# A change to a kernel

A Trainium2 kernel in Tile. Each change is traced through the code before it is run; then its result is given, and at the end why.

## The inputs

From the reference program:

~~~python
D_MODEL = 1024
BATCH = 1
SEQ = 512
DEPTH = 2
N_MIXERS = 2
S5_GROUP = 16
S5_GROUPS = D_MODEL // S5_GROUP
S5_STATE = 64
N_HEADS = 16
HEAD_DIM = D_MODEL // N_HEADS
IDX_HEADS = 8
IDX_DIM = 64
TOPK_MAX = 256
Q_BLOCK = 128
ROPE_THETA = 10000.0
D_FF = ((8 * D_MODEL // 3 + 255) // 256) * 256
N_S5 = (DEPTH + 1) // 2
N_DSA = DEPTH // 2
DSA_PROJ = 3 * D_MODEL + IDX_HEADS * IDX_DIM + IDX_DIM + IDX_HEADS
EPS = 1e-6
kernel_name = 'hybrid_s5_dsa_swiglu_trunk'
_drawn_inputs = setup_inputs
def setup_inputs(seed: int = 0) -> dict:
    key = jax.random.key(seed)
    ks = jax.random.split(key, 20)
    f32 = jnp.float32
    nrm = lambda k, shape, s: jax.random.normal(k, shape, f32) * s
    x = jax.random.normal(ks[0], (BATCH, SEQ, D_MODEL), f32)
    n_idx = jnp.arange(S5_STATE, dtype=f32)
    s5_lambda_re = -0.5 + nrm(ks[1], (N_S5, S5_GROUPS, S5_STATE), 0.01)
    s5_lambda_im = math.pi * n_idx[None, None, :] + nrm(ks[2], (N_S5, S5_GROUPS, S5_STATE), 0.01)
    s5_log_dt = jax.random.uniform(ks[3], (N_S5, S5_GROUPS), f32, math.log(1e-3), math.log(1e-1))
    s5_b_re = nrm(ks[4], (N_S5, S5_GROUPS, S5_STATE, S5_GROUP), (2 * S5_GROUP) ** -0.5)
    s5_b_im = nrm(ks[5], (N_S5, S5_GROUPS, S5_STATE, S5_GROUP), (2 * S5_GROUP) ** -0.5)
    s5_c_re = nrm(ks[6], (N_S5, S5_GROUPS, S5_GROUP, S5_STATE), (2 * S5_STATE) ** -0.5)
    s5_c_im = nrm(ks[7], (N_S5, S5_GROUPS, S5_GROUP, S5_STATE), (2 * S5_STATE) ** -0.5)
    s5_d = nrm(ks[8], (N_S5, D_MODEL), 1.0)
    s5_w_glu = nrm(ks[9], (N_S5, D_MODEL, 2 * D_MODEL), D_MODEL ** -0.5)
    dsa_w_in = nrm(ks[10], (N_DSA, D_MODEL, DSA_PROJ), D_MODEL ** -0.5)
    dsa_q_norm = 1.0 + nrm(ks[11], (N_DSA, HEAD_DIM), 0.02)
    dsa_k_norm = 1.0 + nrm(ks[12], (N_DSA, HEAD_DIM), 0.02)
    dsa_w_o = nrm(ks[13], (N_DSA, D_MODEL, D_MODEL), D_MODEL ** -0.5)
    ffn_w_gate_up = nrm(ks[14], (DEPTH, D_MODEL, 2 * D_FF), D_MODEL ** -0.5)
    ffn_w_down = nrm(ks[15], (DEPTH, D_FF, D_MODEL), D_FF ** -0.5)
    norm_mix = 1.0 + nrm(ks[16], (DEPTH, D_MODEL), 0.02)
    norm_ffn = 1.0 + nrm(ks[17], (DEPTH, D_MODEL), 0.02)
    return {'x': x, 's5_lambda_re': s5_lambda_re, 's5_lambda_im': s5_lambda_im, 's5_log_dt': s5_log_dt,
            's5_b_re': s5_b_re, 's5_b_im': s5_b_im, 's5_c_re': s5_c_re, 's5_c_im': s5_c_im,
            's5_d': s5_d, 's5_w_glu': s5_w_glu, 'dsa_w_in': dsa_w_in, 'dsa_q_norm': dsa_q_norm,
            'dsa_k_norm': dsa_k_norm, 'dsa_w_o': dsa_w_o, 'ffn_w_gate_up': ffn_w_gate_up,
            'ffn_w_down': ffn_w_down, 'norm_mix': norm_mix, 'norm_ffn': norm_ffn}
def setup_inputs(seed=0):
    import zlib
    import numpy as np
    out = dict(_drawn_inputs(seed))
    spreads = {}
    factors = {'s5_lambda_re': 8.0, 'dsa_q_norm': 8.0, 'dsa_k_norm': 8.0, 'norm_mix': 2.902}
    for name, (base, spread) in spreads.items():
        noise = np.random.default_rng([zlib.crc32(name.encode()), seed]).standard_normal(out[name].shape)
        drawn = base * np.exp(spread * noise) if base else spread * noise
        out[name] = jnp.asarray(drawn.astype(out[name].dtype))
    for name, factor in factors.items():
        out[name] = (out[name] * factor).astype(out[name].dtype)
    return out
~~~

## The kernel

This version passes the check below. Parts that the changes do not touch are left out, as marked.

~~~python
from contextlib import ExitStack
import numpy as np
import concourse.bass as bass
import concourse.tile as tile
from concourse import mybir
from concourse.masks import make_identity
from concourse._compat import with_exitstack
F32 = mybir.dt.float32
F32R = mybir.dt.float32r
BF16 = mybir.dt.bfloat16
I32 = mybir.dt.int32
AF = mybir.ActivationFunctionType
ALU = mybir.AluOpType
AX = mybir.AxisListType
PSUM = bass.MemoryType.PSUM
P = 128
D = 1024
S = 512
KT = D // P
FF = 2816
FT = FF // P
EPS = 1e-6
TB = S // P
G = 64
H16 = 16
SP = 64
GP = G // 2
T8 = 8
NCH = S // T8
UN = 8
UGP = GP // UN
GLU_BLOCKS = (0, 0, 4, 4, 2, 2, 2, 2)
ROUND = 12582912.0
# ... lines 34 to 36 left out
EXPC = (1.9875691500e-4, 1.3981999507e-3, 8.3334519073e-3, 4.1665795894e-2, 1.6666665459e-1, 5.0000001201e-1)
TWO_PI = 0.6366197723675814
PIO2 = (1.5703125, 4.837512969970703125e-4, 7.549789948768648e-8)
SINC = (-1.9515295891e-4, 8.3321608736e-3, -1.6666654611e-1)
COSC = (2.443315711809948e-5, -1.388731625493765e-3, 4.166664568298827e-2)
NH = 16
HD = 64
IH = 8
TOPK = 128
FILL = -1.0e30
GONE = -3.0e38
NEG = 2.0**100
NA = 15
NB = 4
def rope_consts():
    inv = (10000.0 ** (-np.arange(0, HD, 2) / HD)).astype(np.float32)
    ang = np.arange(S, dtype=np.float32)[:, None] * inv[None, :]
    cos = np.cos(ang).astype(np.float32)
    sin = np.sin(ang).astype(np.float32)
    return np.concatenate([cos, cos, -sin, sin], axis=1)
class Small:
    def __init__(self, eng, pool, shape, tag):
        self.eng, self.pool, self.shape, self.tag, self.n = eng, pool, list(shape), tag, 0
    def new(self, dt=F32):
        self.n += 1
        return self.pool.tile(self.shape, dt, name=f"{self.tag}{self.n}")
    def tt(self, a, b, op, out=None):
        out = self.new() if out is None else out
        self.eng.tensor_tensor(out, a, b, op=op)
        return out
    def mul(self, a, b, out=None):
        return self.tt(a, b, ALU.mult, out)
    def add(self, a, b, out=None):
        return self.tt(a, b, ALU.add, out)
    def sub(self, a, b, out=None):
        return self.tt(a, b, ALU.subtract, out)
    def ts(self, a, s1, s2, op0, op1=None, out=None):
        out = self.new() if out is None else out
        if op1 is None:
            self.eng.tensor_scalar(out, a, s1, None, op0=op0)
        else:
            self.eng.tensor_scalar(out, a, s1, s2, op0=op0, op1=op1)
        return out
    def stt(self, a, s, b, op0, op1, out=None):
        out = self.new() if out is None else out
        self.eng.scalar_tensor_tensor(out, a, s, b, op0=op0, op1=op1)
        return out
    def exp(self, x, out=None):
        x = self.ts(x, -87.0, 88.0, ALU.max, ALU.min)
        n = self.ts(x, LOG2E, ROUND, ALU.mult, ALU.add)
        self.ts(n, -ROUND, None, ALU.add, out=n)
        r = self.stt(n, -LN2_HI, x, ALU.mult, ALU.add, x)
        self.stt(n, -LN2_LO, r, ALU.mult, ALU.add, r)
        ni = self.new(I32)
        self.eng.tensor_scalar(ni, n, 8388608.0, 127.0 * 8388608.0, op0=ALU.mult, op1=ALU.add)
        q = self.ts(r, EXPC[0], None, ALU.mult, out=n)
        for cf in EXPC[1:] + (1.0,):
            self.stt(q, cf, r, ALU.add, ALU.mult, q)
        return self.stt(q, 1.0, ni.bitcast(F32), ALU.add, ALU.mult, out)
    def cos_sin(self, th):
# ... lines 97 to 114 left out
        self.ts(k, 1.0, None, ALU.add, out=k)
# ... lines 116 to 123 left out
        return self.sub(c, t, c), self.add(s2, t2, s2)
    def cmul(self, ar, ai, br, bi, outr, outi, tmp):
        t1, t2, t3, t4 = tmp
        self.mul(ar, br, t1)
        self.mul(ai, bi, t2)
        self.mul(ar, bi, t3)
        self.mul(ai, br, t4)
        return self.sub(t1, t2, outr), self.add(t3, t4, outi)
class Trunk:
    def __init__(self, tc, ctx):
        self.tc, self.nc = tc, tc.nc
        nc = tc.nc
        self.cp = ctx.enter_context(tc.tile_pool(name="const", bufs=1))
        self.xp = ctx.enter_context(tc.tile_pool(name="xp", bufs=1))
        self.hp = ctx.enter_context(tc.tile_pool(name="hp", bufs=1))
        self.wp = ctx.enter_context(tc.tile_pool(name="wp", bufs=3))
        self.ap = ctx.enter_context(tc.tile_pool(name="ap", bufs=1))
        self.tp = ctx.enter_context(tc.tile_pool(name="tp", bufs=2))
        self.pp = ctx.enter_context(tc.tile_pool(name="pp", bufs=4, space=PSUM))
        self.ident = self.cp.tile([P, P], F32, name="ident")
        make_identity(nc, self.ident)
        self.ones = self.cp.tile([P, P], F32, name="ones")
        nc.vector.memset(self.ones, 1.0)
        self.mean = self.cp.tile([P, 1], F32, name="mean")
        nc.vector.memset(self.mean, 1.0 / D)
        self.mhalf = self.cp.tile([P, 8], F32, name="mhalf")
# ... lines 150 to 152 left out
    def slot(self, tag, shape, name, dt=F32):
        return self.ap.tile(shape, dt, name=name, tag=tag)
    def scratch(self, k, shape, name, dt=F32):
        return self.xp.tile(shape, dt, name=name, tag=f"x{k}")
    def hslot(self, k, shape, name, dt=F32):
        return self.hp.tile(shape, dt, name=name, tag=f"h{k}")
    def tmp(self, tag, name=None):
        bufs = dict(A=2, B=2, ssq=1)[tag]
        return self.tp.tile([P, S], F32, name=name or tag, tag=tag, bufs=bufs)
    def acc(self, which=None):
        if which is None:
            self.turn = 1 - self.turn
            which = self.turn
        return self.pp.tile([P, S], F32, name=f"acc{which}", bufs=2)
    def tr(self):
        return self.pp.tile([P, S], F32, name="tr", bufs=2)
    def lg(self):
        return self.pp.tile([P, S], F32, name="lg", bufs=2)
    def wblock(self, src, nk, cols, lo_engine=None):
        nc = self.nc
        raw_t = self.wp.tile([P, KT * P], F32, name="w_raw", bufs=2)
        hi_t = self.wp.tile([P, KT * P], F32R, name="w_hi", bufs=3)
        lo_t = self.wp.tile([P, KT * P], F32R, name="w_lo", bufs=3)
# ... lines 176 to 184 left out
    def mm3(self, out, whi, wlo, xx, start, stop):
        mm = self.nc.tensor.matmul
        mm(out, lhsT=whi, rhs=xx[:, 0], start=start, stop=False)
        mm(out, lhsT=whi, rhs=xx[:, 1], start=False, stop=False)
        mm(out, lhsT=wlo, rhs=xx[:, 0], start=False, stop=stop)
    def norm_split(self, gain):
        nc = self.nc
        h = []
        ssq = self.tmp("ssq")
        for k in range(KT):
            hk = self.hslot(k, [P, 2, S], f"h{k}", F32R)
            nc.scalar.activation(hk[:, 0], self.x[k], AF.Copy, scale=gain[:, k : k + 1])
            nc.vector.scalar_tensor_tensor(
                hk[:, 1], self.x[k], gain[:, k : k + 1], hk[:, 0], op0=ALU.mult, op1=ALU.subtract)
            if k == 0:
                nc.scalar.activation(ssq, self.x[k], AF.Square)
            else:
                sq = self.tmp("A", "sq")
                nc.scalar.activation(sq, self.x[k], AF.Square)
                nc.vector.tensor_tensor(ssq, ssq, sq, op=ALU.add)
            h.append(hk)
        pr = self.tr()
        for t in range(TB):
            nc.tensor.matmul(pr[:, t : t + 1], lhsT=ssq[:, t * P : (t + 1) * P], rhs=self.mean, start=True, stop=True)
        ms = self.cp.tile([P, TB], F32, name="ms")
        nc.vector.tensor_scalar(ms, pr[:, :TB], EPS, None, op0=ALU.add)
        rt = self.cp.tile([P, TB], F32, name="rt")
        nc.gpsimd.tensor_tensor(rt, ms, self.mhalf[:, :TB], op=ALU.pow)
        return h, rt
    def rinv_bcast(self, rt):
        nc = self.nc
        diag = self.tmp("A", "diag")
        for t in range(TB):
            nc.vector.tensor_scalar(diag[:, t * P : (t + 1) * P], self.ident, rt[:, t : t + 1], None, op0=ALU.mult)
        pb = self.tr()
        nc.tensor.matmul(pb, lhsT=self.ones, rhs=diag, start=True, stop=True)
        rinv = self.tmp("ssq", "rinv")
        nc.vector.tensor_copy(rinv, pb)
        return rinv
    def ffn(self, gain, w_gu, w_dn):
# ... lines 225 to 235 left out
        for f in range(FT):
            ps = []
            for off in (0, FF):
# ... lines 239 to 242 left out
                ps.append(pt)
            g = self.tmp("A", "g")
            nc.vector.tensor_tensor(g, ps[0], rinv, op=ALU.mult)
            nc.scalar.activation(g, g, AF.Silu)
            u = self.tmp("B", "u")
            nc.vector.tensor_tensor(u, ps[1], rinv, op=ALU.mult)
            nc.vector.tensor_tensor(u, u, g, op=ALU.mult)
            if a[f][0] == "a":
                t = self.slot(f"a{f}", [P, 2, S], f"f{f}", F32R)
            else:
                _, i, j = a[f]
                if i not in big:
                    big[i] = self.slot(f"b{i}", [P, 2, 2, S], f"fb{i}", F32R)
                t = big[i][:, j]
            nc.scalar.activation(t[:, 0], u, AF.Copy)
            nc.vector.tensor_tensor(t[:, 1], u, t[:, 0], op=ALU.subtract)
            at.append(t)
        for d in range(KT):
# ... lines 261 to 269 left out
    def s5(self, gain_row, x_ap, lre, lim, ldt, b_re, b_im, c_re, c_im, d_ap, w_glu):
        nc = self.nc
        V, PL, AC, PE = nc.vector, nc.gpsimd, nc.scalar, nc.tensor
        ident = self.ident
        tc = self.tc
        wg = w_glu.rearrange("(k p) f -> p k f", p=P)
        st = ExitStack()
        sp = st.enter_context(tc.tile_pool(name="s5s", bufs=1, side="right"))
        U = [self.hslot(i, [P, 16, NCH], f"U{i}") for i in range(4)]
        def Ug(g):
            return U[g // 16][:, g % 16]
        hB = self.hslot(4, [P, 2, GP, H16], "hB")
        hC = self.hslot(5, [P, 2, GP, H16], "hC")
        Br, Bd, Bs = hB[:, 0], hB[:, 1], hC[:, 0]
        pst = [hC[:, 1].rearrange("p g h -> p (g h)").rearrange("p (k g) -> p k g", k=T8),
               self.tmp("ssq", "psti").rearrange("p (k g) -> p k g", k=T8)]
        Cst = self.hslot(6, [P, G, H16], "Cst")
        Csw = sp.tile([P, G, H16], F32, name="Csw")
        Dd = self.hslot(7, [P, D], "Dd")
        pwr = sp.tile([P, 9, GP], F32, name="pwr")
        pwi = sp.tile([P, 9, GP], F32, name="pwi")
        qr = sp.tile([P, T8, GP], F32, name="qr")
        qi = sp.tile([P, T8, GP], F32, name="qi")
        qs = sp.tile([P, T8, GP], F32, name="qs")
        ephr = sp.tile([P, 6, GP], F32, name="ephr")
        ephi = sp.tile([P, 6, 2, GP], F32, name="ephi")
        r8 = sp.tile([P, GP], F32, name="r8")
        lam = sp.tile([GP, 2, P], F32, name="lam")
        nc.sync.dma_start(out=lam[:, 0], in_=lre.rearrange("(gp g2) p -> gp (g2 p)", g2=2))
        nc.sync.dma_start(out=lam[:, 1], in_=lim.rearrange("(gp g2) p -> gp (g2 p)", g2=2))
        ldt2 = sp.tile([GP, 2], F32, name="ldt2")
        nc.sync.dma_start(out=ldt2, in_=ldt.rearrange("(gp g2) -> gp g2", g2=2))
        bst = []
        for i, a in enumerate((b_re, b_im)):
            t = self.slot(f"b{i}", [GP, P, H16], f"braw{i}")
            nc.sync.dma_start(out=t, in_=a.rearrange("(gp g2) p h -> gp (g2 p) h", g2=2))
            bst.append(t)
        xc = []
        xv = x_ap.rearrange("(c j) d -> c j d", j=T8)
        for j in range(T8):
            t = self.slot(f"a{j}", [NCH, D], f"xc{j}")
            nc.sync.dma_start(out=t, in_=xv[:, j])
            xc.append(t)
        gb = self.slot("a12", [P, GP, 2, H16], "gb")
        nc.sync.dma_start(out=gb.rearrange("p a b c -> p (a b c)"),
                          in_=gain_row.rearrange("(o d) -> o d", o=1).to_broadcast([P, D]))
        craw = self.slot("b2", [P, 8, 3, SP], "craw")
        for i, a in ((0, c_re), (1, c_im), (2, c_re)):
            nc.sync.dma_start(out=craw[:, :, i], in_=a.rearrange("g h p -> (g h) p").rearrange("(q r) p -> r q p", q=8))
        nc.sync.dma_start(out=Dd, in_=d_ap.rearrange("(o d) -> o d", o=1).to_broadcast([P, D]))
        sgn = sp.tile([P, 1], F32, name="sgn")
        V.memset(sgn[:SP], 1.0)
        V.memset(sgn[SP:], -1.0)
        ldb = sp.tile([GP, 2, SP], F32, name="ldb")
        V.tensor_copy(ldb, ldt2.unsqueeze(2).to_broadcast([GP, 2, SP]))
        pp = self.tr()
        PE.transpose(pp[:, 0:GP], lam[:, 0], ident[:GP, :GP])
        PE.transpose(pp[:, GP : 2 * GP], lam[:, 1], ident[:GP, :GP])
        PE.transpose(pp[:, 2 * GP : 3 * GP], ldb.rearrange("p a b -> p (a b)"), ident[:GP, :GP])
        prm = sp.tile([P, 3, GP], F32, name="prm")
        V.tensor_copy(prm.rearrange("p a b -> p (a b)"), pp[:, : 3 * GP])
        sm = Small(V, sp, [P, GP], "sm")
        cm = [sm.new() for _ in range(4)]
        lr, li = prm[:, 0], prm[:, 1]
        dt = sm.exp(prm[:, 2])
        er = sm.exp(sm.mul(lr, dt))
        co, si = sm.cos_sin(sm.mul(li, dt))
        V.memset(pwr[:, 0], 1.0)
        V.memset(pwi[:, 0], 0.0)
        ar = sm.mul(er, co, pwr[:, 1])
        ai = sm.mul(er, si, pwi[:, 1])
        den = sm.mul(lr, lr, cm[0])
        d2 = sm.mul(li, li, cm[1])
        a1 = sm.ts(ar, -1.0, None, ALU.add)
        rd = sm.add(den, d2, cm[2])
        V.reciprocal(rd, rd)
        fr = sm.mul(a1, lr)
        t1 = sm.mul(ai, li, cm[0])
        fi = sm.mul(ai, lr)
        t2 = sm.mul(a1, li, cm[1])
        sm.add(fr, t1, fr)
        sm.sub(fi, t2, fi)
        sm.mul(fr, rd, fr)
        sm.mul(fi, rd, fi)
        pwt = self.scratch(3, [P, 4, 4, GP], "pwt")
        for k0, n in ((1, 1), (2, 2), (4, 4)):
            sc = Small(V, sp, [P, n, GP], f"pw{n}_")
            tmp = [pwt[:, i, :n] for i in range(4)]
            mr = pwr[:, k0].unsqueeze(1).to_broadcast([P, n, GP])
            mi = pwi[:, k0].unsqueeze(1).to_broadcast([P, n, GP])
            sc.cmul(pwr[:, 1 : 1 + n], pwi[:, 1 : 1 + n], mr, mi,
                    pwr[:, k0 + 1 : k0 + 1 + n], pwi[:, k0 + 1 : k0 + 1 + n], tmp)
        sc = Small(V, sp, [P, T8, GP], "qf")
        qt = self.scratch(4, [P, 2, T8, GP], "qt")
        q3 = self.scratch(3, [P, 2, T8, GP], "q3")
        sc.cmul(pwr[:, 0:T8], pwi[:, 0:T8], fr.unsqueeze(1).to_broadcast([P, T8, GP]),
                fi.unsqueeze(1).to_broadcast([P, T8, GP]), qr, qi, [qt[:, 0], qt[:, 1], qs, q3[:, 0]])
        V.tensor_tensor(qs, qr, qi, op=ALU.add)
        bi = self.scratch(2, [P, GP, H16], "bi")
        for i, t in ((0, Br), (1, bi)):
            pb = self.tr()
            for h in range(H16):
                PE.transpose(pb[:, h * GP : (h + 1) * GP], bst[i][:, :, h], ident[:GP, :GP])
            for g2 in range(2):
                hs = slice(g2 * SP, (g2 + 1) * SP)
                V.tensor_tensor(t[hs], pb[hs].rearrange("p (h g) -> p g h", h=H16), gb[hs, :, g2], op=ALU.mult)
        V.tensor_tensor(Bs, Br, bi, op=ALU.add)
        V.tensor_tensor(Bd, bi, Br, op=ALU.subtract)
        e = er
        for i in range(3):
            e = sm.mul(e, e, r8 if i == 2 else e)
        sg = Small(PL, sp, [P, GP], "sg")
        cg = [sg.new() for _ in range(4)]
        for i in range(3):
            co, si = sg.cmul(co, si, co, si, ephr[:, 0] if i == 2 else co, ephi[:, 0, 1] if i == 2 else si, cg)
        for i in range(1, 6):
            sg.cmul(ephr[:, i - 1], ephi[:, i - 1, 1], ephr[:, i - 1], ephi[:, i - 1, 1], ephr[:, i], ephi[:, i, 1], cg)
        PL.tensor_scalar(ephi[:, :, 0], ephi[:, :, 1], -1.0, None, op0=ALU.mult)
        for q in range(0, 8, 4):
            for i, t in ((0, Cst), (1, Csw)):
                pc = self.tr()
                for k in range(4):
                    PE.transpose(pc[:, k * P : (k + 1) * P], craw[:, q + k, i : i + 2].rearrange("p a b -> p (a b)"), ident)
                AC.activation(t[:, q * 8 : (q + 4) * 8].rearrange("p g h -> p (g h)"), pc, AF.Copy, scale=sgn)
        for i in range(2):
            for g2 in range(2):
                src = slice(g2 * SP, (g2 + 1) * SP)
                dst = slice(i * SP, (i + 1) * SP)
                AC.activation(pst[0][dst, :, g2::2], pwr[src, 1 : 1 + T8], AF.Copy)
                AC.activation(pst[1][dst, :, g2::2], pwi[src, 1 : 1 + T8], AF.Copy, scale=(-1.0, 1.0)[i])
        V.tensor_tensor(Dd, Dd, gb.rearrange("p a b c -> p (a b c)"), op=ALU.mult)
        dv = Dd.rearrange("p (g h) -> p g h", h=H16)
        PL.affine_select(out=dv, in_=dv, compare_op=ALU.is_equal, fill=0.0, base=-(P - H16),
                         pattern=[[0, G], [-1, H16]], channel_multiplier=1)
        ss = sp.tile([NCH, T8], F32, name="ss")
        for j in range(T8):
            junk = self.slot("a14", [NCH, D], "junk")
            AC.activation(junk, xc[j], AF.Square, accum_out=ss[:, j : j + 1])
        V.tensor_scalar(ss, ss, 1.0 / D, EPS, op0=ALU.mult, op1=ALU.add)
        rj = sp.tile([NCH, T8], F32, name="rj")
        PL.tensor_tensor(rj, ss, self.mhalf[:NCH, :T8], op=ALU.pow)
        def tokens(q):
            xn = self.slot(("b0", "b1")[q % 2], [NCH, 8, T8, H16], "xn")
            for j in range(T8):
                i_ = xc[j][:, q * P : (q + 1) * P].rearrange("p (g h) -> p g h", h=H16)
                if j % 4:
                    AC.activation(xn[:, :, j], i_, AF.Copy, scale=rj[:, j : j + 1])
                else:
                    V.tensor_scalar(xn[:, :, j], i_, rj[:, j : j + 1], None, op0=ALU.mult)
            pu = self.tr()
            for g in range(8):
                PE.transpose(pu[:, g * NCH : (g + 1) * NCH], xn[:, g].rearrange("p j h -> p (j h)"), ident[:NCH, :NCH])
            AC.activation(U[q // 2][:, (q % 2) * 8 : (q % 2 + 1) * 8].rearrange("p g c -> p (g c)"), pu, AF.Copy)
        NG = UGP * 2 * H16
        MM = []
        CZ = []
        for i in range(2):
            m = self.slot(f"a{10 + i}", [P, T8, NG], f"M{i}")
            PL.memset(m, 0.0)
            MM.append(m)
            cz = sp.tile([P, 2, UGP, 2, H16], F32, name=f"Cz{i}")
            PL.memset(cz, 0.0)
            CZ.append(cz)
        RT = self.scratch(7, [P, 2, UGP, NCH], "RT")
        PL.memset(RT, 0.0)
        y = []
        sh4 = [P, UGP, T8, H16]
        def unit_tables(u):
            gs = slice(u * UGP, (u + 1) * UGP)
            def pw(t):
                return t[:, ::-1, gs].rearrange("p k g -> p g k").unsqueeze(3).to_broadcast(sh4)
            def tb(t):
                return t[:, gs].unsqueeze(2).to_broadcast(sh4)
            W = self.slot(f"a{8 + u % 2}", [P, 2, UGP, T8, H16], "W")
            k1 = self.scratch(0, sh4, "k1")
            k2 = self.scratch(1, sh4, "k2")
            V.tensor_tensor(k1, tb(Br), pw(qs), op=ALU.mult)
            V.tensor_tensor(k2, tb(Bs), pw(qi), op=ALU.mult)
            V.tensor_tensor(W[:, 0], k1, k2, op=ALU.subtract)
            V.tensor_tensor(k2, tb(Bd), pw(qr), op=ALU.mult)
            V.tensor_tensor(W[:, 1], k1, k2, op=ALU.add)
            WT = self.slot("a12", [P, 2, UGP, P], "WT")
            for i in range(2):
                pt = self.tr()
                for j in range(UGP):
                    PE.transpose(pt[:, j * P : (j + 1) * P], W[:, i, j].rearrange("p s h -> p (s h)"), ident)
                AC.activation(WT[:, i].rearrange("p a b -> p (a b)"), pt, AF.Copy)
            cz = CZ[u % 2]
            for i in range(2):
                for g2 in range(2):
                    AC.activation(cz[g2 * SP : (g2 + 1) * SP, i, :, g2],
                                  Cst[i * SP : (i + 1) * SP, u * 8 + g2 : u * 8 + 8 : 2], AF.Copy)
            pk = self.tr()
            for j in range(UGP):
                o = pk[:, j * 2 * H16 : (j + 1) * 2 * H16]
                for i in range(2):
                    PE.matmul(o, lhsT=W[:, i, j].rearrange("p s h -> p (s h)"),
                              rhs=cz[:, i, j].rearrange("p a b -> p (a b)"), start=i == 0, stop=i == 1)
            Kd = sp.tile([P, NG], F32, name="Kd", bufs=2)
            V.tensor_tensor(Kd, pk[:, :NG], Dd[:, u * NG : (u + 1) * NG], op=ALU.add)
            M = MM[u % 2]
            for i in range(T8):
                nc.sync.dma_start(out=M[0 : (i + 1) * H16, i], in_=Kd[(T8 - 1 - i) * H16 : P])
            E = self.tp.tile([P, 2, UGP, NCH], F32, name="E", tag="A")
            ES = self.tp.tile([P, 2, UGP, NCH], F32, name="ES", tag="B")
            PL.memset(E[:, 0, :, 0:1], 1.0)
            PL.memset(E[:, 1, :, 0:1], 0.0)
            for i in range(6):
                n = 1 << i
                sh = [P, 2, UGP, n]
                e1t = sp.tile([P, 2, UGP, NCH // 2], F32, name="e1")
                e2t = sp.tile([P, 2, UGP, NCH // 2], F32, name="e2")
                e1, e2 = e1t[:, :, :, :n], e2t[:, :, :, :n]
                mr = ephr[:, i, gs].unsqueeze(1).unsqueeze(3).to_broadcast(sh)
                mi = ephi[:, i, :, gs].unsqueeze(3).to_broadcast(sh)
                PL.tensor_tensor(e1, E[:, :, :, :n], mr, op=ALU.mult)
                PL.tensor_tensor(e2, E[:, ::-1, :, :n], mi, op=ALU.mult)
                PL.tensor_tensor(E[:, :, :, n : 2 * n], e1, e2, op=ALU.add)
            AC.activation(ES[:, 0], E[:, 1], AF.Copy)
            AC.activation(ES[:, 1], E[:, 1], AF.Copy, scale=-1.0)
            AC.activation(RT[:, u % 2, :, 1:], r8[:, gs].unsqueeze(2).to_broadcast([P, UGP, NCH - 1]), AF.Copy)
            return WT, M, E, ES
        def unit_scan(u, WT, M, E, ES):
            ps = self.lg()
            S4 = ps.rearrange("p (i g c) -> p i g c", i=2, g=UGP)
            for i in range(2):
                for j in range(UGP):
                    for g2 in range(2):
                        hs = slice(g2 * SP, (g2 + 1) * SP)
                        PE.matmul(S4[hs, i, j], lhsT=WT[:, i, j, hs], rhs=Ug((u * UGP + j) * 2 + g2),
                                  start=True, stop=True)
            sh = [P, 2, UGP, NCH]
            z1 = self.scratch(2, sh, "z1")
            z2 = self.scratch(3, sh, "z2")
            z = self.scratch(4, sh, "z")
            Eb = E[:, 0:1].to_broadcast(sh)
            V.tensor_tensor(z1, S4, Eb, op=ALU.mult)
            V.tensor_tensor(z2, S4[:, ::-1], ES, op=ALU.mult)
# ... lines 508 to 512 left out
            X = self.scratch(5 + u % 2, [P, UGP, 2, NCH], "X")
            PL.memset(X[:, :, :, 0:1], 0.0)
            z1 = self.scratch(2, sh, "z1")
            z2 = self.scratch(3, sh, "z2")
            V.tensor_tensor(z1, z, Eb, op=ALU.mult)
            V.tensor_tensor(z2, z[:, ::-1], ES[:, ::-1], op=ALU.mult)
            for i in range(2):
                for g2 in range(2):
                    hs = slice(g2 * SP, (g2 + 1) * SP)
                    V.tensor_tensor(X[i * SP : (i + 1) * SP, :, g2, 1:], z1[hs, i, :, : NCH - 1],
                                    z2[hs, i, :, : NCH - 1], op=ALU.add)
            return X
        def unit_out(u, X, M):
            VV = self.slot("a13", [P, 8, T8, H16], "VV")
            Mv = M.rearrange("p i (g h) -> p i g h", h=H16)
            yg = self.slot("a14", [NCH, T8, 8, H16], "yg")
            for b in range(2):
                g0 = u * 8 + b * 4
                v = VV[:, b * 4 : b * 4 + 4]
                def tb(t):
                    return t[:, g0 : g0 + 4].unsqueeze(2).to_broadcast(sh4)
                def pw(t):
                    return t[:, :, g0 : g0 + 4].rearrange("p k g -> p g k").unsqueeze(3).to_broadcast(sh4)
                k2 = self.scratch(1, sh4, "k2")
                V.tensor_tensor(v, tb(Cst), pw(pst[0]), op=ALU.mult)
                V.tensor_tensor(k2, tb(Csw), pw(pst[1]), op=ALU.mult)
                V.tensor_tensor(v, v, k2, op=ALU.add)
                py = self.acc()
                for j in range(4):
                    o = py[:NCH, j * P : (j + 1) * P]
                    PE.matmul(o, lhsT=Ug(g0 + j), rhs=Mv[:, :, b * 4 + j], start=True, stop=False)
                    PE.matmul(o, lhsT=X[:, b * 2 + j // 2, j % 2], rhs=v[:, j].rearrange("p i h -> p (i h)"),
                              start=False, stop=True)
                AC.activation(yg[:, :, b * 4 : b * 4 + 4].rearrange("p i g h -> p g i h"),
                              py[:NCH].rearrange("p (g i h) -> p g i h", g=4, i=T8), AF.Gelu_apprx_tanh)
            pt = self.tr()
            for i in range(T8):
                PE.transpose(pt[:, i * NCH : (i + 1) * NCH], yg[:, i].rearrange("p g h -> p (g h)"), ident[:NCH, :NCH])
            yk = self.slot(f"a{u}", [P, 2, S], f"y{u}", F32R)
            pv = pt.rearrange("p (i c) -> p i c", c=NCH)
            hi = yk[:, 0].rearrange("p (c i) -> p i c", i=T8)
            lo = yk[:, 1].rearrange("p (c i) -> p i c", i=T8)
            AC.activation(hi, pv, AF.Copy)
            V.tensor_tensor(lo, pv, hi, op=ALU.subtract)
            y.append(yk)
        part, cut = {}, {}
        def glu_sum(d, i, k0, k1):
            whi, wlo = self.wblock(wg[:, k0:k1, i * D + d * P : i * D + (d + 1) * P], k1 - k0, P)
            pt = self.acc()
            for k in range(k0, k1):
                self.mm3(pt, whi[:, k - k0], wlo[:, k - k0], y[k], k == k0, k == k1 - 1)
            return pt
        def glu_part(d, i, k):
            if d // 2 not in part:
                part[d // 2] = self.slot(f"b{d // 2}", [P, 2, 2, S], "part")
            AC.activation(part[d // 2][:, d % 2, i], glu_sum(d, i, 0, k), AF.Copy)
            cut[d, i] = k
        todo = [(d, i) for d in reversed(range(KT)) for i in range(2)]
        tokens(0)
        tab = unit_tables(0)
        for u in range(UN):
            nxt = unit_tables(u + 1) if u + 1 < UN else None
            if u == 0:
                tokens(1)
            X = unit_scan(u, *tab)
            if u == 0:
                for q in range(2, UN):
                    tokens(q)
            for _ in range(GLU_BLOCKS[u]):
                glu_part(*todo.pop(0), u)
            unit_out(u, X, tab[1])
# ... lines 584 to 586 left out
        for t in range(TB):
            r = self.slot(f"a{8 + t}", [P, D], f"xr{t}")
            nc.sync.dma_start(out=r, in_=xt[:, t])
            xr.append(r)
        self.x = []
        for k in range(KT):
            xk = self.xp.tile([P, S], F32, name=f"xk{k}", tag=f"x{k}")
            px = self.tr()
            for t in range(TB):
                PE.transpose(px[:, t * P : (t + 1) * P], xr[t][:, k * P : (k + 1) * P], ident)
            AC.activation(xk, px, AF.Copy)
            self.x.append(xk)
        for d in range(KT):
            ps = []
            for i in (1, 0):
                ps.append(glu_sum(d, i, cut[d, i], KT))
            sg = self.tmp("A", "sg")
            vl = self.tmp("B", "vl")
            V.tensor_tensor(sg, ps[0], part[d // 2][:, d % 2, 1], op=ALU.add)
            AC.activation(sg, sg, AF.Sigmoid)
            V.tensor_tensor(vl, ps[1], part[d // 2][:, d % 2, 0], op=ALU.add)
            V.tensor_tensor(vl, vl, sg, op=ALU.mult)
            V.tensor_tensor(self.x[d], self.x[d], vl, op=ALU.add)
        st.close()
    def rope(self, out, src, tab, t, nh, a, b):
        nc = self.nc
        H = HD // 2
        cosb = tab[:, t, 0:HD].unsqueeze(1).to_broadcast([P, nh, HD])
        nc.vector.tensor_tensor(a, src, cosb, op=ALU.mult)
        for lo, hi in ((0, H), (H, 0)):
            nc.vector.tensor_tensor(
                b[:, :, lo : lo + H], src[:, :, hi : hi + H],
                tab[:, t, HD + lo : HD + lo + H].unsqueeze(1).to_broadcast([P, nh, H]), op=ALU.mult)
        nc.vector.tensor_tensor(out, a, b, op=ALU.add)
    def dsa(self, gain, w_in, qg, kg, w_o, rope_ap):
        nc, tc = self.nc, self.tc
        V, PL, AC, PE = nc.vector, nc.gpsimd, nc.scalar, nc.tensor
# ... lines 624 to 626 left out
        sp = st.enter_context(tc.tile_pool(name="dsas", bufs=1, side="right", reuse_waits="tile"))
        h, rt = self.norm_split(gain)
        rtab = self.slot("b3", [P, 3, TB, 2 * HD], "rtab")
        nc.sync.dma_start(out=rtab[:, 0], in_=rope_ap.rearrange("(t p) c -> p t c", p=P))
        H = HD // 2
        for i, g in ((1, qg), (2, kg)):
            gbt = sp.tile([P, HD], F32, name=f"rope_g{i}")
            nc.sync.dma_start(out=gbt, in_=g.rearrange("(o d) -> o d", o=1).to_broadcast([P, HD]))
            for dst, src in ((slice(0, HD), slice(0, HD)), (slice(HD, HD + H), slice(H, HD)),
                             (slice(HD + H, 2 * HD), slice(0, H))):
                n = dst.stop - dst.start
                V.tensor_tensor(rtab[:, i, :, dst], rtab[:, 0, :, dst],
                                gbt[:, src].unsqueeze(1).to_broadcast([P, TB, n]), op=ALU.mult)
        itab, qtab, ktab = rtab[:, 0], rtab[:, 1], rtab[:, 2]
        masks = [sp.tile([P, (b + 1) * P], F32, name=f"mask{b}") for b in range(TB)]
        V.memset(masks[0], 0.0)
        PL.affine_select(out=masks[0], in_=masks[0], compare_op=ALU.is_ge, fill=-NEG, base=0,
                         pattern=[[-1, P]], channel_multiplier=1)
        r2 = sp.tile([P, TB], F32, name="r2")
        V.tensor_tensor(r2, rt, rt, op=ALU.mult)
        wsc = sp.tile([P, TB], F32, name="wsc")
        V.tensor_scalar(wsc, r2, float(IH**-0.5 * HD**-0.5), None, op0=ALU.mult)
        V.tensor_scalar(r2, r2, 1.0 / HD, None, op0=ALU.mult)
        wi = sp.tile([P, TB, IH], F32, name="wi")
        nsq = sp.tile([P, TB, NH], F32, name="nsq")
        vv = [self.slot(t, [P, D], "v" + t) for t in ("a13", "a14")]
        vb = self.slot("b2", [P, 2, D], "vb2")
        vv += [vb[:, 0], vb[:, 1]]
        qi = [[big[:, 2 * e : 2 * e + 2] for e in range(2)]
              for big in (self.slot(f"b{i}", [P, 4, S], f"qi{i}", F32R) for i in range(2))]
        ki = self.slot("a12", [P, 2, S], "ki", F32R)
        def weights(c0, n):
            nk = min(KT, KT * P // n)
            out = []
            for k0 in range(0, KT, nk):
                m = min(nk, KT - k0)
                whi, wlo = self.wblock(win[:, k0 : k0 + m, c0 : c0 + n], m, n, PL)
                out += [(whi[:, j], wlo[:, j]) for j in range(m)]
            return out
        def project(w, t, n):
            pt = self.acc(0)
            ts = slice(t * P, (t + 1) * P)
            for k, (whi, wlo) in enumerate(w):
                for i, (l, ww) in enumerate(((0, whi), (1, whi), (0, wlo))):
                    PE.matmul(pt[:, :n], lhsT=h[k][:, l, ts], rhs=ww, start=(k == 0 and i == 0),
                              stop=(k == KT - 1 and i == 2))
            return pt
        def head_norm(src, nh, t, out, scale):
            sqv = self.tmp("B", "hn_sq")[:, : nh * HD].rearrange("p (h d) -> p h d", d=HD)
            AC.activation(sqv, src, AF.Square)
            ms = sp.tile([P, 4], F32, name="hn_ms", bufs=2)
            V.reduce_sum(ms[:, :nh], sqv, axis=AX.X)
            V.tensor_scalar(ms[:, :nh], ms[:, :nh], r2[:, t : t + 1], EPS, op0=ALU.mult, op1=ALU.add)
            pw = sp.tile([P, 4], F32, name="hn_pw", bufs=2)
            PL.tensor_tensor(pw[:, :nh], ms[:, :nh], self.mhalf[:, :nh], op=ALU.pow)
            V.tensor_scalar(out, pw[:, :nh], rt[:, t : t + 1], scale, op0=ALU.mult, op1=ALU.mult)
        def hv(ap, nh):
            return ap[:, : nh * HD].rearrange("p (h d) -> p h d", d=HD)
        def rope(src, tab, t, nh):
            ab = self.tmp("A", "rope_ab")
            ro = self.tmp("A", "rope_o")
            self.rope(hv(ro, nh), src, tab, t, nh, hv(ab, nh), hv(ab[:, S // 2 :], nh))
            return ro
        def put_T(ro, t):
            pt = self.tr()
            for i in range(2):
                PE.transpose(pt[:, i * P : (i + 1) * P], ro[:, i * P : (i + 1) * P], self.ident)
            v = pt[:, : 2 * P].rearrange("p (i c) -> p i c", i=2)
            return v[:HD], v[HD:]
        def put_q(dst, ro, t):
            ts = slice(t * P, (t + 1) * P)
            for e, v in enumerate(put_T(ro, t)):
                AC.activation(dst[e][:HD, :, ts], v, AF.Copy)
                V.tensor_tensor(dst[e][HD:, :, ts], v, dst[e][:HD, :, ts], op=ALU.subtract)
        def put_k(dst, low, ro, t):
            ts = slice(t * P, (t + 1) * P)
            for e, v in enumerate(put_T(ro, t)):
                AC.activation(dst[e][:HD, :, ts], v, AF.Copy)
                V.tensor_tensor(low[e][:HD, :, ts], v, dst[e][:HD, :, ts], op=ALU.subtract)
                AC.activation(dst[e][HD:, :, ts], v, AF.Copy)
        def index_heads():
# ... lines 708 to 714 left out
            for t in range(TB):
# ... lines 716 to 719 left out
                kf = sp.tile([P, 1], F32, name="kf", bufs=2)
# ... lines 721 to 729 left out
        def score():
            for b in range(1, TB):
                L = (b + 1) * P
                sc = masks[b]
                for i in range(IH):
# ... lines 735 to 738 left out
                    rl = sp.tile([P, S], F32, name="pe", bufs=3)
# ... lines 740 to 748 left out
        def select():
            for b in range(1, TB):
                sc = masks[b]
                for r in range(TOPK // 8):
                    m8 = sp.tile([P, 8], F32, name="m8", bufs=4)
                    V.max(m8, sc)
                    V.match_replace(out=sc, in_to_replace=m8, in_values=sc, imm_value=GONE)
                    if r == TOPK // 8 - 1:
                        V.tensor_scalar(sc, sc, GONE / 2, -NEG, op0=ALU.is_gt, op1=ALU.mult)
                    yield
        def values(s):
            w = weights(2 * D + s * 4 * HD, 4 * HD)
            for t in range(TB):
                pt = project(w, t, 4 * HD)
                AC.activation(vv[t][:, s * 4 * HD : (s + 1) * 4 * HD], pt[:, : 4 * HD], AF.Copy, scale=rt[:, t : t + 1])
                yield
        qk = {}
        def queries_keys(s):
# ... lines 767 to 770 left out
            for t in range(TB):
                pk = project(w, t, 4 * HD)
                fk = sp.tile([P, 4], F32, name="fk", bufs=2)
# ... lines 774 to 785 left out
        def make_o(i):
            if i in (0, 2, 5):
                self.ob = self.slot({0: "b0", 2: "b1", 5: "b3"}[i], [P, 2, 2, S], f"o{i}", F32R)
            oo.append(self.slot({4: "a12", 7: "a0"}[i], [P, 2, S], f"o{i}", F32R) if i in (4, 7)
                      else self.ob[:, {0: 0, 1: 1, 2: 0, 3: 1, 5: 0, 6: 1}[i]])
            return oo[-1]
        def attend(s):
            q, k, kl = qk[s]
            po = [self.acc(1) for _ in range(2)]
            rs = sp.tile([P, 2, TB, 2], F32, name="rs", bufs=2)
            for b in range(TB):
                L = (b + 1) * P
                for i in range(4):
# ... lines 799 to 804 left out
                    pe = sp.tile([P, S], F32, name="pe", bufs=3)
                    nm = sp.tile([P, 1], F32, name="nm", bufs=4)
                    V.tensor_tensor_reduce(out=pe[:, :L], in0=pl[:, :L], in1=masks[b], scale=nsq[:, b, hh : hh + 1],
                                           scalar=-GONE, op0=ALU.add, op1=ALU.min, accum_out=nm)
                    sm = sp.tile([P, 1], F32, name="sm", bufs=4)
# ... lines 810 to 814 left out
                    pT = sp.tile([P, S], F32, name="pT", bufs=2)
# ... lines 816 to 831 left out
        def out_proj(half):
            for d in range(KT):
                whi, wlo = self.wblock(wo[:, half * 4 : half * 4 + 4, d * P : (d + 1) * P], 4, P)
                pt = self.acc(0)
                for j in range(4):
                    self.mm3(pt, whi[:, j], wlo[:, j], oo[half * 4 + j], j == 0, j == 3)
                V.tensor_tensor(self.x[d], pt, self.x[d], op=ALU.add)
                yield
        def mix(a, b, na, nb):
            live = True
            while live:
                live = False
                for g, n in ((a, na), (b, nb)):
                    for _ in range(n):
                        live = next(g, self) is not self or live
# ... lines 847 to 851 left out
        for _ in out_proj(1):
            pass
        st.close()
    def store(self, out):
        nc = self.nc
        ov = out.rearrange("(t p) d -> p t d", p=P)
        for k in range(KT):
            pt = self.tr()
            for t in range(TB):
                nc.tensor.transpose(pt[:, t * P : (t + 1) * P], self.x[k][:, t * P : (t + 1) * P], self.ident)
            o = self.tmp("A", "o")
            nc.scalar.activation(o, pt, AF.Copy)
            nc.sync.dma_start(out=ov[:, :, k * P : (k + 1) * P], in_=o.rearrange("p (t c) -> p t c", c=P))
# ... lines 865 to 868 left out
):
# ... lines 870 to 872 left out
    grow = m.cp.tile([3 * KT, P], F32, name="grow")
    for i, a in enumerate((norm_ffn[0], norm_mix[1], norm_ffn[1])):
        nc.sync.dma_start(out=grow[i * KT : (i + 1) * KT], in_=a.rearrange("(k p) -> k p", p=P))
    gains = m.cp.tile([P, 3 * KT], F32, name="gains")
# ... lines 877 to 883 left out
_INS = [
# ... lines 885 to 888 left out
_OUTS = [((1, 512, 1024), "float32")]
def kernel(**inputs):
# ... lines 891 to 899 left out
    for name, a in named.items():
        arrays[f"in_{name}_dram"] = a
        args.append(nc.dram_tensor(f"in_{name}_dram", a.shape, _mybir.dt.from_np(a.dtype), kind="ExternalInput").ap())
    for i, (shape, dtype) in enumerate(_OUTS):
        dt = _mybir.dt.from_np(_np.dtype(dtype))
        args.append(nc.dram_tensor(f"out_{i}_dram", shape, dt, kind="ExternalOutput").ap())
# ... lines 906 to 910 left out
~~~

## The check

Each version is built for the chip and then run in the instruction-level simulator with its race detector on. The run must end, and the outputs must be finite and agree with the reference within bounds. A version can fail by a data race, a semaphore race, a deadlock, NaN or inf, wrong values, a read of memory that it has not written, or a refusal by the build. The simulator fills memory that was never written with NaN and refuses most reads of bytes that still belong to an earlier tile. Tile gives a tile its slot at its first write; tiles of one tag take their slots in the order in which the code first writes them, while other ready work may be reordered; a deadlock over slots is found when the kernel is built.

## Change 1, to the kernel above

~~~diff
--- before.py
+++ after.py
@@ -286,10 +286,9 @@
         Cst = self.hslot(6, [P, G, H16], "Cst")
         Csw = sp.tile([P, G, H16], F32, name="Csw")
         Dd = self.hslot(7, [P, D], "Dd")
-        pwr = sp.tile([P, 9, GP], F32, name="pwr")
-        pwi = sp.tile([P, 9, GP], F32, name="pwi")
-        qr = sp.tile([P, T8, GP], F32, name="qr")
-        qi = sp.tile([P, T8, GP], F32, name="qi")
+        pqr = sp.tile([P, 9, 2, GP], F32, name="pqr")
+        pqi = sp.tile([P, 9, 2, GP], F32, name="pqi")
+        pwr, pwi, qr, qi = pqr[:, :, 0], pqi[:, :, 0], pqr[:, :T8, 1], pqi[:, :T8, 1]
         qs = sp.tile([P, T8, GP], F32, name="qs")
         ephr = sp.tile([P, 6, GP], F32, name="ephr")
         ephi = sp.tile([P, 6, 2, GP], F32, name="ephi")
@@ -304,15 +303,15 @@
             t = self.slot(f"b{i}", [GP, P, H16], f"braw{i}")
             nc.sync.dma_start(out=t, in_=a.rearrange("(gp g2) p h -> gp (g2 p) h", g2=2))
             bst.append(t)
+        gb = self.slot("a12", [P, GP, 2, H16], "gb")
+        nc.sync.dma_start(out=gb.rearrange("p a b c -> p (a b c)"),
+                          in_=gain_row.rearrange("(o d) -> o d", o=1).to_broadcast([P, D]))
         xc = []
         xv = x_ap.rearrange("(c j) d -> c j d", j=T8)
         for j in range(T8):
             t = self.slot(f"a{j}", [NCH, D], f"xc{j}")
             nc.sync.dma_start(out=t, in_=xv[:, j])
             xc.append(t)
-        gb = self.slot("a12", [P, GP, 2, H16], "gb")
-        nc.sync.dma_start(out=gb.rearrange("p a b c -> p (a b c)"),
-                          in_=gain_row.rearrange("(o d) -> o d", o=1).to_broadcast([P, D]))
         craw = self.slot("b2", [P, 8, 3, SP], "craw")
         for i, a in ((0, c_re), (1, c_im), (2, c_re)):
             nc.sync.dma_start(out=craw[:, :, i], in_=a.rearrange("g h p -> (g h) p").rearrange("(q r) p -> r q p", q=8))
@@ -328,6 +327,16 @@
         PE.transpose(pp[:, 2 * GP : 3 * GP], ldb.rearrange("p a b -> p (a b)"), ident[:GP, :GP])
         prm = sp.tile([P, 3, GP], F32, name="prm")
         V.tensor_copy(prm.rearrange("p a b -> p (a b)"), pp[:, : 3 * GP])
+        bi = self.scratch(2, [P, GP, H16], "bi")
+        for i, t in ((0, Br), (1, bi)):
+            pb = self.tr()
+            for h in range(H16):
+                PE.transpose(pb[:, h * GP : (h + 1) * GP], bst[i][:, :, h], ident[:GP, :GP])
+            for g2 in range(2):
+                hs = slice(g2 * SP, (g2 + 1) * SP)
+                V.tensor_tensor(t[hs], pb[hs].rearrange("p (h g) -> p g h", h=H16), gb[hs, :, g2], op=ALU.mult)
+        V.tensor_tensor(Bs, Br, bi, op=ALU.add)
+        V.tensor_tensor(Bd, bi, Br, op=ALU.subtract)
         sm = Small(V, sp, [P, GP], "sm")
         cm = [sm.new() for _ in range(4)]
         lr, li = prm[:, 0], prm[:, 1]
@@ -343,61 +352,40 @@
         a1 = sm.ts(ar, -1.0, None, ALU.add)
         rd = sm.add(den, d2, cm[2])
         V.reciprocal(rd, rd)
-        fr = sm.mul(a1, lr)
+        fr = sm.mul(a1, lr, qr[:, 0])
         t1 = sm.mul(ai, li, cm[0])
-        fi = sm.mul(ai, lr)
+        fi = sm.mul(ai, lr, qi[:, 0])
         t2 = sm.mul(a1, li, cm[1])
         sm.add(fr, t1, fr)
         sm.sub(fi, t2, fi)
         sm.mul(fr, rd, fr)
         sm.mul(fi, rd, fi)
-        pwt = self.scratch(3, [P, 4, 4, GP], "pwt")
-        for k0, n in ((1, 1), (2, 2), (4, 4)):
-            sc = Small(V, sp, [P, n, GP], f"pw{n}_")
-            tmp = [pwt[:, i, :n] for i in range(4)]
-            mr = pwr[:, k0].unsqueeze(1).to_broadcast([P, n, GP])
-            mi = pwi[:, k0].unsqueeze(1).to_broadcast([P, n, GP])
-            sc.cmul(pwr[:, 1 : 1 + n], pwi[:, 1 : 1 + n], mr, mi,
-                    pwr[:, k0 + 1 : k0 + 1 + n], pwi[:, k0 + 1 : k0 + 1 + n], tmp)
-        sc = Small(V, sp, [P, T8, GP], "qf")
-        qt = self.scratch(4, [P, 2, T8, GP], "qt")
-        q3 = self.scratch(3, [P, 2, T8, GP], "q3")
-        sc.cmul(pwr[:, 0:T8], pwi[:, 0:T8], fr.unsqueeze(1).to_broadcast([P, T8, GP]),
-                fi.unsqueeze(1).to_broadcast([P, T8, GP]), qr, qi, [qt[:, 0], qt[:, 1], qs, q3[:, 0]])
+        sm.cmul(fr, fi, ar, ai, qr[:, 1], qi[:, 1], cm)
+        sm.cmul(ar, ai, ar, ai, pwr[:, 2], pwi[:, 2], cm)
+        sm.cmul(pwr[:, 2], pwi[:, 2], pwr[:, 2], pwi[:, 2], pwr[:, 4], pwi[:, 4], cm)
+        for k0 in (2, 4):
+            pt_ = [self.scratch(3 + i, [P, 2, k0, 2, GP], f"pt{i}") for i in range(2)]
+            sh = [P, k0, 2, GP]
+            mr, mi = (t[:, k0].unsqueeze(1).unsqueeze(2).to_broadcast(sh) for t in (pwr, pwi))
+            Small(V, sp, sh, "").cmul(pqr[:, 0:k0], pqi[:, 0:k0], mr, mi, pqr[:, k0 : 2 * k0], pqi[:, k0 : 2 * k0],
+                                      [pt_[i // 2][:, i % 2] for i in range(4)])
+        sm.cmul(pwr[:, 4], pwi[:, 4], pwr[:, 4], pwi[:, 4], pwr[:, 8], pwi[:, 8], cm)
         V.tensor_tensor(qs, qr, qi, op=ALU.add)
-        bi = self.scratch(2, [P, GP, H16], "bi")
-        for i, t in ((0, Br), (1, bi)):
-            pb = self.tr()
-            for h in range(H16):
-                PE.transpose(pb[:, h * GP : (h + 1) * GP], bst[i][:, :, h], ident[:GP, :GP])
-            for g2 in range(2):
-                hs = slice(g2 * SP, (g2 + 1) * SP)
-                V.tensor_tensor(t[hs], pb[hs].rearrange("p (h g) -> p g h", h=H16), gb[hs, :, g2], op=ALU.mult)
-        V.tensor_tensor(Bs, Br, bi, op=ALU.add)
-        V.tensor_tensor(Bd, bi, Br, op=ALU.subtract)
         e = er
         for i in range(3):
             e = sm.mul(e, e, r8 if i == 2 else e)
-        sg = Small(PL, sp, [P, GP], "sg")
-        cg = [sg.new() for _ in range(4)]
-        for i in range(3):
-            co, si = sg.cmul(co, si, co, si, ephr[:, 0] if i == 2 else co, ephi[:, 0, 1] if i == 2 else si, cg)
+        def twice(c, s_, co_, so):
+            sm.mul(s_, s_, cm[0])
+            sm.stt(s_, 2.0, c, ALU.mult, ALU.mult, so)
+            sm.ts(cm[0], -2.0, 1.0, ALU.mult, ALU.add, co_)
+        ca, sa = sm.new(), sm.new()
+        twice(co, si, ca, sa)
+        twice(ca, sa, co, si)
+        twice(co, si, ephr[:, 0], ephi[:, 0, 1])
         for i in range(1, 6):
-            sg.cmul(ephr[:, i - 1], ephi[:, i - 1, 1], ephr[:, i - 1], ephi[:, i - 1, 1], ephr[:, i], ephi[:, i, 1], cg)
-        PL.tensor_scalar(ephi[:, :, 0], ephi[:, :, 1], -1.0, None, op0=ALU.mult)
-        for q in range(0, 8, 4):
-            for i, t in ((0, Cst), (1, Csw)):
-                pc = self.tr()
-                for k in range(4):
-                    PE.transpose(pc[:, k * P : (k + 1) * P], craw[:, q + k, i : i + 2].rearrange("p a b -> p (a b)"), ident)
-                AC.activation(t[:, q * 8 : (q + 4) * 8].rearrange("p g h -> p (g h)"), pc, AF.Copy, scale=sgn)
-        for i in range(2):
-            for g2 in range(2):
-                src = slice(g2 * SP, (g2 + 1) * SP)
-                dst = slice(i * SP, (i + 1) * SP)
-                AC.activation(pst[0][dst, :, g2::2], pwr[src, 1 : 1 + T8], AF.Copy)
-                AC.activation(pst[1][dst, :, g2::2], pwi[src, 1 : 1 + T8], AF.Copy, scale=(-1.0, 1.0)[i])
-        V.tensor_tensor(Dd, Dd, gb.rearrange("p a b c -> p (a b c)"), op=ALU.mult)
+            twice(ephr[:, i - 1], ephi[:, i - 1, 1], ephr[:, i], ephi[:, i, 1])
+        V.tensor_scalar(ephi[:, :, 0], ephi[:, :, 1], -1.0, None, op0=ALU.mult)
+        PL.tensor_tensor(Dd, Dd, gb.rearrange("p a b c -> p (a b c)"), op=ALU.mult)
         dv = Dd.rearrange("p (g h) -> p g h", h=H16)
         PL.affine_select(out=dv, in_=dv, compare_op=ALU.is_equal, fill=0.0, base=-(P - H16),
                          pattern=[[0, G], [-1, H16]], channel_multiplier=1)
@@ -420,6 +408,19 @@
             for g in range(8):
                 PE.transpose(pu[:, g * NCH : (g + 1) * NCH], xn[:, g].rearrange("p j h -> p (j h)"), ident[:NCH, :NCH])
             AC.activation(U[q // 2][:, (q % 2) * 8 : (q % 2 + 1) * 8].rearrange("p g c -> p (g c)"), pu, AF.Copy)
+        tokens(0)
+        for q in range(0, 8, 4):
+            for i, t in ((0, Cst), (1, Csw)):
+                pc = self.tr()
+                for k in range(4):
+                    PE.transpose(pc[:, k * P : (k + 1) * P], craw[:, q + k, i : i + 2].rearrange("p a b -> p (a b)"), ident)
+                AC.activation(t[:, q * 8 : (q + 4) * 8].rearrange("p g h -> p (g h)"), pc, AF.Copy, scale=sgn)
+        for i in range(2):
+            for g2 in range(2):
+                src = slice(g2 * SP, (g2 + 1) * SP)
+                dst = slice(i * SP, (i + 1) * SP)
+                AC.activation(pst[0][dst, :, g2::2], pwr[src, 1 : 1 + T8], AF.Copy)
+                AC.activation(pst[1][dst, :, g2::2], pwi[src, 1 : 1 + T8], AF.Copy, scale=(-1.0, 1.0)[i])
         NG = UGP * 2 * H16
         MM = []
         CZ = []
@@ -568,7 +569,6 @@
             AC.activation(part[d // 2][:, d % 2, i], glu_sum(d, i, 0, k), AF.Copy)
             cut[d, i] = k
         todo = [(d, i) for d in reversed(range(KT)) for i in range(2)]
-        tokens(0)
         tab = unit_tables(0)
         for u in range(UN):
             nxt = unit_tables(u + 1) if u + 1 < UN else None
~~~

### Trace

1. The hunks in order.
 - `pwr, pwi, qr, qi` become views of two tiles `pqr, pqi` of `[P, 9, 2, GP]` in `sp`.
 - The `gb` load (tag a12) moves ahead of the `xc` loads (a0 to a7).
 - The `bi` block (tag x2, two `tr` PSUM tiles, reads of `bst` in b0/b1 and of `gb`, writes to `Br`, `Bs`, `Bd`) moves ahead of `sm`.
 - `fr, fi` now live in `qr[:, 0]` and `qi[:, 0]`. The power tables are built by doubling, with scratch tags x3 and x4.
 - The phase doubling moves from `sg` on GpSimd to `twice` on VectorE. The `ephi` negation moves to VectorE and the `Dd` product to GpSimd.
 - `tokens(0)` moves ahead of the `Cst`/`Csw` and `pst` blocks, and both blocks move after the definition of `tokens`.
 - The old `tokens(0)` before `unit_tables(0)` goes.

2. Views. `pwr = pqr[:, :, 0]` is `[P, 9, GP]` with a step of 64 elements; `qr = pqr[:, :T8, 1]` is `[P, 8, GP]`. Among the readers are `pw(qi)`, `pw(qr)` through `t[:, ::-1, gs]`, the `pst` copies through `pwr[src, 1 : 1 + T8]`, and the sum `qs`. Each has one partition dim and at most three free dims, `sh4` being `[P, 4, 8, 16]` with a broadcast last dim. Is there an unwritten element? `pqr[:, 8, 1]` and `pqi[:, 8, 1]` are never written. `qr` stops at index 7, and the loop's reads are `pqr[:, 0:k0]` with k0 at most 4. No read reaches them.

3. Space. The two tiles take 2 x 9 x 2 x 32 x 4 = 4608 B against 2 x (1152 + 1024) = 4352 B, so 256 B more. Gone are `fr`, `fi`, and the four `cg` tiles, 128 B each, 768 B; `ca, sa` add 256 B. The pool shrinks by 256 B as counted. The scratch tiles at k0 = 4 hold 2 x 4 x 2 x 32 = 512 floats, equal to `pwt` and `qt`. Closed.

4. The seed of the tables. `fr = sm.mul(a1, lr, qr[:, 0])` returns its `out`, so `fr` is that view. `t1` is `cm[0]`, `t2` is `cm[1]`, `rd` is `cm[2]`. Does the next `sm.cmul(fr, fi, ar, ai, qr[:, 1], qi[:, 1], cm)` destroy one that is still needed? The last uses are `sm.add(fr, t1, fr)`, `sm.sub(fi, t2, fi)` and `sm.mul(fi, rd, fi)`, all printed before it. `cm[3]` is first written as `t4` in that call, then read. Values: `fr = (a1*lr + ai*li)/den` and `fi = (ai*lr - a1*li)/den`, unchanged, and `qr[:, 1] + i qi[:, 1] = f*a`.

5. The doubling by hand. `pwr[:, 0]`, `pwi[:, 0]` are set by the retained memsets, and `pwr[:, 1]` by `sm.mul(er, co, pwr[:, 1])`. Then a^2 goes to index 2 and a^4 to index 4.
 - k0 = 2: `pqr[:, 0:2]` holds (1, f) and (a, fa). Multiplied by a^2 it fills indices 2 and 3 with (a^2, fa^2), (a^3, fa^3).
 - k0 = 4: indices 0..3 times a^4 fill 4..7.
 - last: index 8 is the square of index 4.
 All nine powers and eight q entries exist.

6. Suspicion: index k0 is both the multiplier `mr` and part of the output `pqr[:, k0 : 2 * k0]`. `cmul` forms `t1` to `t4` first and only then `self.sub(t1, t2, outr), self.add(t3, t4, outi)`, so no product reads an overwritten multiplier. The rewritten value is 1*a^2 - 0 and is the same. VectorE read-after-write through SBUF needs a wait; the Trainium skill warns that the engine's drain is no data fence. These are plain tile accesses with visible patterns, so Tile emits those waits. The four product tiles are `pt_[0][:, 0]`, `[:, 1]`, `pt_[1][:, 0]`, `[:, 1]`, all distinct. Shapes agree: `[P, GP]` unsqueezed twice is `[P, 1, 1, GP]`, broadcast to `[P, k0, 2, GP]`. `Small(V, sp, sh, "")` never calls `new`, as every `out` is given.

7. Scratch reuse. Tag x3 goes k0=2 `pt0`, k0=4 `pt0`, then `z2`; x4 goes `pt1`, `pt1`, then `z`; each earlier tile's last reader precedes the next tile's first write. x2 goes `bi`, then `z1`. `bi` ends with `V.tensor_tensor(Bd, bi, Br, op=ALU.subtract)`, before any scan. Closed.

8. The moved `bi` block. Its inputs `bst` and `gb` are DMA-loaded in earlier lines, `ident` is made in the constructor, `Br`, `Bd`, `Bs` are named at the top. PSUM `tr` has two buffers: `pp`, `pb`, `pb`. `pp` is freed by the `prm` copy that precedes the block. The `V.tensor_tensor` there takes one PSUM input and starts its SBUF input and output on the same partitions. Closed.

9. `twice`. `sm.mul(s_, s_, cm[0])` gives s^2, the `stt` gives (s*2)*c, and `ts` gives 1 - 2s^2. Trips: (co, si) to (ca, sa), back to (co, si), then to `ephr[:, 0]`, `ephi[:, 0, 1]`: three doublings, angle x8, as before. The loop i = 1..5 fills indices 1..5. No call has an output equal to its own input. The old `co, si` are last read by the first call of `twice`, before the second overwrites them. `cm[0]` is finished by the last `sm.cmul`.

10. Does the new doubling lose accuracy? A perturbation gives dc' = -4s ds and ds' = 2c ds + 2s dc. Along the circle the factor is 2, as before; the determinant is 8s^2, so the radial factor is 4s^2, whose mean logarithm over angles is 0, against 2 each step for the old square. Eight steps give tangentially about 256 x 6e-8 = 1.5e-5. An orbit stuck near 2pi/3 would have radial factor 3, some 4e-4, for a handful of the 4096 states. That error enters one state among 64 of a group. It is small; the bound itself is not printed, so a little doubt stays.

11. Engine moves. `PL.tensor_tensor(Dd, Dd, gb...)` has SBUF operands only, so GpSimd's lack of PSUM access does not bite. Its successor `PL.affine_select` works on the same partitions and Tile tracks the dependency. `V.tensor_scalar(ephi[:, :, 0], ephi[:, :, 1], ...)` reads entries 0..5, all written by step 9, and its later reader is GpSimd in `unit_tables`, a tracked cross-engine dependency.

12. The earlier `tokens(0)`. It reads `rj`, `xc`, `ident`; `rj` is written by the `PL.tensor_tensor` pow just above the definition. `xn` takes b0 after `braw0`, whose readers are the transposes in step 8, earlier. `U[0]` is the first h0 tile. Can the slots cycle? Order of `tr`: pp, pb, pb, pu, four pc, then those of `unit_tables(0)`. `pu` needs DMA data, the squares, and the pow, none of which needs a later `tr`. It is freed by the ScalarE copy to `U`. b0 continues with `tokens(2)`, in code order. No later `tokens(0)` repeats. No cycle.

13. Moved `Cst`, `Csw`, `pst`. Before their readers `unit_tables(0)` and `unit_out`, both blocks have run. `pst` reads `pwr` 1..8, complete by step 5, and `sgn`, `craw` are earlier. `pst[0]` uses `hC[:, 1]` while `Bs` uses `hC[:, 0]`: disjoint halves.

14. The `gb` load's move changes only queue order; a12 still goes `gb`, then `WT`, whose copy follows the last `gb` reader (`Dd`), a wait Tile places. Inside `cos_sin` the lines are left out; only its two returned tiles are used, `c` and `s2`, as already written over by the old doubling.

15. Weighing. No step ends in a fault. The riskiest access is the overlapping multiplier at index k0, closed by `cmul` writing `outr` only after all four products. What remains is the unprinted tolerance against step 10. Forecast: it passes.

Verdict before the run: it passes the check (chance of passing: 92 in 100).

### Result

The version passed the check.

## Why change 1 passed

A near version read memory that it had not written, or went out of bounds:

~~~text
RuntimeError: Attempt to read data for sbuf tensor pqr_100 (id: 20) accessed memory that's uninitialized
~~~

From that version to this one:

~~~diff
--- before.py
+++ after.py
@@ -363,4 +363,5 @@
         sm.cmul(fr, fi, ar, ai, qr[:, 1], qi[:, 1], cm)
         sm.cmul(ar, ai, ar, ai, pwr[:, 2], pwi[:, 2], cm)
+        sm.cmul(pwr[:, 2], pwi[:, 2], pwr[:, 2], pwi[:, 2], pwr[:, 4], pwi[:, 4], cm)
         for k0 in (2, 4):
             pt_ = [self.scratch(3 + i, [P, 2, k0, 2, GP], f"pt{i}") for i in range(2)]
~~~

The place most easily broken is the power table's seed. The loop `for k0 in (2, 4):` takes its multipliers from `t[:, k0]` of `pwr` and `pwi`. The trip k0 = 2 writes only `pqr[:, 2:4]` and `pqi[:, 2:4]`, so index 4 does not exist when k0 = 4 reads it, unless something earlier wrote it. The line `sm.cmul(pwr[:, 2], pwi[:, 2], pwr[:, 2], pwi[:, 2], pwr[:, 4], pwi[:, 4], cm)` does that.

The near version lacks exactly this line, and its message names `pqr_100` as uninitialized. The read is `pwr[:, 4]` as `mr` in the trip k0 = 4, since without the line nothing writes index 4 before that trip's products are formed.

With the line in place, a^2 and a^4 seed the loop, indices 0 to 7 hold both a power and its product with f, and index 8 gets the square of index 4. `pqr[:, 8, 1]` is never written, and no printed line reads it.

The overlap of the multiplier with output index k0 holds because `cmul` forms all four products before `self.sub(t1, t2, outr)`. The rule, from the stated check and the message: a VectorE read of SBUF that nothing wrote is refused. The pass is the simulator's; the chip was not run.

The trace in hindsight. The forecast was right. Step 5 decided it: of "Then a^2 goes to index 2 and a^4 to index 4", the a^4 half is what the near version lacks; it still writes a^2 to index 2. Step 6 closes the overlap correctly.

Step 2 is false in "the loop's reads are `pqr[:, 0:k0]` with k0 at most 4". The loop also reads index k0 itself, 2 then 4, of `pwr` and `pwi` through `mr` and `mi`; the read at index 4 is the one that failed in the near version. Its finding still stands, because those are powers at index 4 or below and not the unwritten `pqr[:, 8, 1]`.

The pass settles step 10's doubt for this check: the new phase doubling stays within its bounds. Step 14 sets `cos_sin`'s left-out lines aside and rests only on its printed return.

To carry over. When a table is rebuilt by doubling in place, list for each trip the multiplier's index and the earlier line that wrote it, and check that an output covering that index is written only after its products are formed.
